# A change to a kernel

A Trainium2 kernel in raw Bass. Each change is traced through the code before it is run; then its result is given, and at the end why.

## The inputs

From the reference program:

~~~python
D_MODEL = 2048
BATCH = 1
SEQ = 256
DEPTH = 1
ATTN_WIDTH = D_MODEL // 2
HEAD_DIM_ATTN = 128
N_HEADS_ATTN = ATTN_WIDTH // HEAD_DIM_ATTN
DILATION_PATTERNS = ((128, 1), (512, 4), (2048, 16))
RET_WIDTH = D_MODEL // 2
N_HEADS_RET = 4
RET_V_DIM = RET_WIDTH // N_HEADS_RET
RET_QK_DIM = RET_V_DIM // 2
RET_CHUNK = 128
MIX_WIDTH = ATTN_WIDTH + RET_WIDTH
IN_SPLIT_SIZES = (ATTN_WIDTH, ATTN_WIDTH, ATTN_WIDTH, ATTN_WIDTH,
                  N_HEADS_RET * RET_QK_DIM, N_HEADS_RET * RET_QK_DIM, RET_WIDTH, RET_WIDTH)
IN_PROJ_WIDTH = sum(IN_SPLIT_SIZES)
IN_SPLIT_IDX = tuple(int(i) for i in np.cumsum(IN_SPLIT_SIZES)[:-1])
NORM_EPS = 1e-6
MASK_VALUE = -1e30
DEPTH_2 = 2
N_A = DEPTH_2 // 2
N_B = DEPTH_2 - N_A
A_QK_DIM = 128
A_V_DIM = 2 * A_QK_DIM
A_HEADS = D_MODEL // A_V_DIM
A_WIDTH = A_HEADS * A_V_DIM
B_HEAD_DIM = 128
B_HEADS = D_MODEL // B_HEAD_DIM
B_WIDTH = B_HEADS * B_HEAD_DIM
BLOCK = 128
NEG = -1e30
EPS = 1e-5
_drawn_inputs = setup_inputs
def setup_inputs(seed=0):
    out = dict(first_inputs(seed))
    for name, value in second_inputs(seed + 1).items():
        if name != "x":
            out[name + "_2"] = value
    return out
def setup_inputs(seed=0):
    import zlib
    import numpy as np
    out = dict(_drawn_inputs(seed))
    spreads = {}
    factors = {'norm_gain': 8.0,
     'b_ada': 3.62,
     'final_gain': 2.694,
     'b_mod_2': 5.839,
     'a_lam_k2_2': 8.0,
     'a_subln_g_2': 8.0,
     'kv_b_mod_2': 8.0}
    for name, (base, spread) in spreads.items():
        noise = np.random.default_rng([zlib.crc32(name.encode()), seed]).standard_normal(out[name].shape)
        drawn = base * np.exp(spread * noise) if base else spread * noise
        out[name] = __import__('jax').numpy.asarray(drawn.astype(out[name].dtype))
    for name, factor in factors.items():
        out[name] = (out[name] * factor).astype(out[name].dtype)
    return out
~~~

## The kernel

This version passes the check below. Parts that the changes do not touch are left out, as marked.

~~~python
import math
from contextlib import ExitStack
import numpy as np
import concourse.bass as bass
from concourse import mybir
F32 = mybir.dt.float32
F32R = mybir.dt.float32r
ALU = mybir.AluOpType
ACT = mybir.ActivationFunctionType
P = 128
D = 2048
SEQ = 256
TT = SEQ // P
KT = D // P
CHUNK = 512
# ... lines 16 to 18 left out
LEAD = 4
# ... lines 20 to 22 left out
TURNS = KT // 2
# ... lines 24 to 28 left out
WIDE = 256
# ... lines 30 to 81 left out
def rounds_at(pair, h):
# ... lines 83 to 85 left out
    if pair in TURN_ENDS and h == TURN_END_AT:
        return [(TURN_ENDS[pair], r) for r in range(GATED_ROUNDS, TURNS)]
# ... lines 88 to 145 left out
def two_blocks(nc, a, out):
# ... lines 147 to 169 left out
    with ExitStack() as ctx:
# ... lines 171 to 174 left out
        def sem(name):
            return ctx.enter_context(nc.semaphore(name))
        resid = sb("resid", [P, TT, D])
        act_hi = sb("act_hi", [P, KT, SEQ], F32R)
        act_lo = sb("act_lo", [P, KT, SEQ], F32R)
        area = sb("area", [P, 3, TT, D])
        Q, K, V = 0, 1, 2
        w_hi = sb("w_hi", [P, LEAD, STEP_KT, CHUNK], F32R)
        with nc.sbuf_tensor("raw", [P, SLOTS, STEP_KT, CHUNK], F32) as raw:
            pass
        w_lo = sb("w_lo", [P, SLOTS, STEP_KT, CHUNK], F32R)
        gw = sb("gw", [P, GEMV_RING, D])
        c_act = sb("c_act", [P, D])
# ... lines 188 to 203 left out
        squares = sb("squares", [P, WIDE])
# ... lines 205 to 212 left out
        subln = sb("subln", [P, WIDE])
        b_forget = sb("b_forget", [P, FOX_HEADS])
        decay = sb("decay", [P, 2 * RET_HEADS])
        ls = sb("ls", [P, 7, TT * FOX_HEADS])
        lam = sb("lam", [P, 8])
        side = sb("side", [P, 2, CHUNK])
        banks = [psum(f"bank{i}", [P, CHUNK]) for i in range(8)]
        acc_banks, t_bank, s_banks, o_bank = banks[0:4], banks[4], banks[5:7], banks[7]
        ident_landed = sem("ident_landed")
        vecs_landed = sem("vecs_landed")
        c_landed = [sem(f"c_landed{i}") for i in range(2)]
        smalls_landed = sem("smalls_landed")
        bias_first = sem("bias_first")
        x_landed = [sem(f"x_landed{tt}") for tt in range(TT)]
        raw_landed = [sem(f"raw_landed{i}") for i in range(SLOTS)]
        gw_landed = [sem(f"gw_landed{i}") for i in range(HEAD_RING)]
        rows_landed = sem("rows_landed")
        bias_landed = [sem(f"bias_landed{i}") for i in range(2)]
        stored = sem("stored")
        hi_ready = sem("hi_ready")
        lo_ready = sem("lo_ready")
        half_used = sem("half_used")
        parted = sem("parted")
        evacuated = sem("evacuated")
        gated = sem("gated")
        gate_stored = sem("gate_stored")
        gate_landed = sem("gate_landed")
# ... lines 240 to 247 stand in the diff
        head_hi = sem("head_hi")
        head_lo = sem("head_lo")
        summed = sem("summed")
        measured = sem("measured")
        gemv_used = sem("gemv_used")
        t_ready = sem("t_ready")
        t_free = sem("t_free")
        turned = sem("turned")
        turned_hi = sem("turned_hi")
        turned_lo = sem("turned_lo")
        shifted = sem("shifted")
        scored = sem("scored")
        maxed = sem("maxed")
        exped = sem("exped")
        mixed = sem("mixed")
        weighed = sem("weighed")
        finished = sem("finished")
        dve_chain = sem("dve_chain")
        consts_ready = sem("consts_ready")
        forget_split = sem("forget_split")
        forget_copied = sem("forget_copied")
        silu_ready = sem("silu_ready")
        xhat_ready = sem("xhat_ready")
        scales_ready = sem("scales_ready")
        sigmoid_to_act = sem("sigmoid_to_act")
        sigmoid_to_dve = sem("sigmoid_to_dve")
        lam_products = sem("lam_products")
# ... lines 275 to 291 left out
        def decay_table(h):
            return area[:, K, h // 2, 1024 + (h % 2) * 512:1024 + (h % 2) * 512 + 512]
# ... lines 294 to 297 left out
        def k_src(layer, u, tt):
            if is_ret(layer, u):
                c = q_cols(layer, u) + HEAD
                return area[:, Q, tt, c:c + HEAD]
            return area[:, K, tt, u * HEAD:(u + 1) * HEAD]
# ... lines 303 to 314 left out
        def row_of(v):
            return v.rearrange("(a n) -> a n", a=1).broadcast_to([P, v.shape[0]])
# ... lines 317 to 320 left out
        def gemv_slot(g):
# ... lines 322 to 324 left out
            else:
                dst = area[:, (K, V)[i - GEMV_RING], :, 1024:2048]
            return dst, gw_landed[i], 16 * sum(row_slot(f) == i for f in range(g + 1))
        def mod_at(g):
            return (g % 2, g // 2) if g < HEAD_TILES else (g // KT, g % KT)
        ret_qk = area[:, Q, :, 1024:2048].rearrange("p t (h c e) -> p t c h e", c=2, e=HEAD)
        def part(q, tt):
            if q in (6, 7):
                return area[:, K, tt, 1024 + (q - 6) * CHUNK:1024 + (q - 5) * CHUNK]
            which, col = (V, 1024 + (q - 8) * CHUNK) if q >= 8 else (q // 2, q % 2 * CHUNK)
            return area[:, which, tt, col:col + CHUNK]
        def part_scale(q):
            return QK_SCALE if q in (0, 1, 7) else 1.0
        def turn_bank(m, r):
            return banks[4 + r % TURN_BANKS]
        def row_places(layer):
            return (area[:, Q, 0], area[:, Q, 1]) if layer == 1 else (area[:, K, 1], area[:, V, 0])
        def root_at(layer, s):
            u = s - 3
            return u if 0 <= u < UNITS[layer] and is_normed(layer, u) else None
        def steps_of(pair, half):
            for layer in range(3):
                at = half + PAIR_STEPS * (pair - ATTENTION_PAIR[layer])
                if at in STEP_AT[layer]:
                    return layer, STEP_AT[layer][at]
            return None
        w_steps = a["t_steps"]
        MOD_SRC = ([(a["t_ada"], D * i) for i in range(3)] + [(a["t_mod0"], D * i) for i in range(3)]
                   + [(a["t_kv_mod"], D * i) for i in range(2)] + [(a["t_mod1"], D * i) for i in range(3)])
        SMALLS, SMALLS_AT = 12, 32
        gate_rows = nc.dram_tensor("gate_rows", (3, D), F32, kind="Internal").ap()
# ... lines 356 to 364 stand in the diff
                            (probs_t[:, 0], a["t_fwd"]), (probs_t[:, 1], a["t_bwd"]),
                            (probs[:, 512:512 + KT * FOX_HEADS], a["t_forget"]),
                            (subln[:], row_of(a["a_subln_g_2"][0])),
                            (b_forget[:], row_of(a["kv_b_f_2"])),
                            (probs[:, 0:128], row_of(a["a_lam_q1_2"][0])),
                            (probs[:, 128:256], row_of(a["a_lam_q2_2"][0])),
                            (probs[:, 256:384], row_of(a["a_lam_k1_2"][0])),
                            (probs[:, 384:512], row_of(a["a_lam_k2_2"][0])),
                            (neg_upto[:], a["t_neg_upto"]))[n]
                sp.dma_start(dst, src).then_inc(smalls_landed, 16)
            def load_step(row, j):
                sp.dma_start(raw[:, j % SLOTS].rearrange("p k n -> p (k n)"), w_steps[bass.ds(row, P), :]
                             ).then_inc(raw_landed[j % SLOTS], 16)
            for k in range(FRONT_STEPS):
                if k == 2:
                    sp.wait_ge(gw_landed[1], 16)
                if k < HEAD_STEPS:
                    wait(sp, lo_ready, k - LEAD + 1)
                wait(sp, half_used, k - SLOTS + 1)
                load_step(k * P, k)
                if 0 <= k - SMALLS_AT < SMALLS:
                    small_load(k - SMALLS_AT)
                if 0 <= k - SMALLS_AT - SMALLS < 2:
                    i = k - SMALLS_AT - SMALLS
                    sp.dma_start(bias[:, i], a["t_dil"][i]).then_inc(bias_first, 16)
            with sp.Fori(0, WEIGHT_CHUNKS) as i:
                for j in range(STEPS):
                    k = FRONT_STEPS + j
                    sp.wait_ge(half_used, i * STEPS + (k - SLOTS + 1))
                    load_step(i * (STEPS * P) + k * P, j)
            for n in range(2 * TT):
                tt, cols = n // 2, slice(n % 2 * D // 2, (n % 2 + 1) * D // 2)
                sp.wait_ge(resid_ready, 2 * TT + n + 1)
                sp.dma_start(out[0, tt * P:(tt + 1) * P, cols], resid[:, tt, cols]).then_inc(stored, 16)
# ... lines 399 to 404 stand in the diff
                if row_before(g) is not None:
                    pool.wait_ge(gemv_used, row_before(g) + 1)
                if g == 3 * KT + GEMV_RING - 1:
                    pool.wait_ge(gemv_used, 3 * KT)
                    pool.dma_start(c_act[:], row_of(a["c_2"][0])).then_inc(c_landed[1], 16)
                b, k = mod_at(g)
                src, row = MOD_SRC[b]
                pool.dma_start(dst, src[row + k * P:row + (k + 1) * P].rearrange("p (t n) -> p t n", t=TT)
                               ).then_inc(landed, 16)
                if b - 1 in GATES and k == GEMV_RING - 1:
                    store_gate(GATES.index(b - 1))
            def store_gate(layer):
                pool.wait_ge(mod_ready, GATES[layer] - 1)
                pool.dma_start(gate_rows[layer].rearrange("(p k) -> p k", p=P), mod[:, GATES[layer]]
                               ).then_inc(gate_stored, 16)
            def inverse_root(key):
                if key[0] == "head":
                    _, layer, u = key
                    n = HEAD_ROOTS[key]
                    pool.wait_ge(squared, TT * (n + 1))
                    nc.gpsimd.tensor_scalar(mean_sq[:], square_sums[:], 1.0 / WIDE, EPS if layer == 1 else NORM_EPS,
                                            ALU.mult, ALU.add).then_inc(meaned, 1)
                    pool.wait_ge(meaned, n + 1)
                elif key[0] == "x":
                    pool.wait_ge(consts_ready, 1)
                    pool.wait_ge(x_squared, TT)
                    nc.gpsimd.tensor_scalar(mean_sq[:], square_sums[:], 1.0 / D, NORM_EPS,
                                            ALU.mult, ALU.add).then_inc(x_meaned, 1)
                    pool.wait_ge(x_meaned, 1)
                elif key == ("norm", 2):
                    for tt in range(TT):
                        pool.wait_ge(var_ready, 2 + tt + 1)
                        nc.gpsimd.tensor_tensor(rstd[:, tt:tt + 1], mean_sq[:, tt:tt + 1], minus_half[:, tt:tt + 1],
                                                ALU.pow).then_inc(root_ready, 1)
                    return
                else:
                    pool.wait_ge(var_ready, key[1] + 1)
                nc.gpsimd.tensor_tensor(rstd[:], mean_sq[:], minus_half[:], ALU.pow).then_inc(root_ready, 1)
            def loads_after(pair):
                steps = gemv_steps(pair)
                for h in range(PAIR_STEPS):
                    for at, g in steps:
                        if h <= at < h + 1 and g + GEMV_RING < MODS * KT:
                            load(g + GEMV_RING)
                    if steps_of(pair, h):
# ... lines 450 to 456 stand in the diff
            pool.wait_ge(raw_landed[1], 16)
            for g in range(2, HEAD_TILES + GEMV_RING):
                load(g)
            for p in range(FIRST_PAIR, PAIRS):
                loads_after(p)
                if p == max(PAIR_TILES):
                    store_gate(2)
                if p - 1 in OUT_PAIR:
                    inverse_root(("norm", OUT_PAIR.index(p - 1)))
# ... lines 466 to 484 stand in the diff
                    pe.wait_ge(lo_ready, n + 1)
                    for c in range(2):
                        for tt in range(TT):
                            dst = banks[4 * half + 2 * c + tt][:]
                            hi = act_hi[:, kt, tt * P:(tt + 1) * P]
                            lo = act_lo[:, kt, tt * P:(tt + 1) * P]
                            nc.tensor.matmul(dst, hi, w_hi[:, n % LEAD, c], start=(kt == 0), stop=False)
                            nc.tensor.matmul(dst, hi, w_lo[:, n % SLOTS, c], start=False, stop=False)
                            last = nc.tensor.matmul(dst, lo, w_hi[:, n % LEAD, c], start=False,
                                                    stop=(kt == HALF_KT - 1))
                    last.then_inc(half_used, 1)
            def short(n):
                q, kt0, m, j = short_of(n)
                if j == 0 and kt0 == 0:
                    pe.wait_ge(parted, 2 * (m + 1) if m < 2 else 8 + 2 * (m - 1))
                elif j == 0 and m < 2:
                    pe.wait_ge(parted, 8 + 2 * (len(FIRST_ORDER) - 1 + m))
                elif j == 0:
                    pe.wait_ge(evacuated, 2 * (m - 1))
                if kt0 and m == 0:
                    pe.wait_ge(head_hi, kt0 + STEP_KT * (j + 1))
                    pe.wait_ge(head_lo, kt0 + STEP_KT * (j + 1))
                pe.wait_ge(lo_ready, n + 1)
                for k in range(STEP_KT):
                    kt = kt0 + STEP_KT * j + k
                    for tt in range(TT):
                        dst = acc_banks[2 * (m % 2) + tt][:]
                        hi = act_hi[:, kt, tt * P:(tt + 1) * P]
                        lo = act_lo[:, kt, tt * P:(tt + 1) * P]
                        nc.tensor.matmul(dst, hi, w_hi[:, n % LEAD, k], start=(kt == kt0), stop=False)
                        nc.tensor.matmul(dst, hi, w_lo[:, n % SLOTS, k], start=False, stop=False)
                        last = nc.tensor.matmul(dst, lo, w_hi[:, n % LEAD, k], start=False,
                                                stop=(kt == kt0 + HALF_KT - 1))
                last.then_inc(half_used, 1)
            def turn_round(m, src, r):
                wait(pe, turned_lo, TURNS * (m - 1) + (r - TURN_BANKS + 1 if r >= TURN_BANKS else 0))
# ... lines 521 to 537 left out
            def tile_products(c, j, k, tt):
# ... lines 539 to 542 left out
                nc.tensor.matmul(dst, hi, w_hi[:, j % LEAD, k], start=(kt == 0), stop=False)
                nc.tensor.matmul(dst, hi, w_lo[:, j % SLOTS, k], start=False, stop=False)
                return nc.tensor.matmul(dst, lo, w_hi[:, j % LEAD, k], start=False, stop=(kt == KT - 1))
            def last_pair():
                p = PAIRS - 1
                for h in range(PAIR_STEPS - LEAD):
                    half(0, p, h // STEPS, h % STEPS)
                for tt in range(TT):
                    for j in range(STEPS - LEAD, STEPS):
# ... lines 552 to 564 left out
            def turn_and_pair(m, src, t_used):
# ... lines 566 to 569 left out
                for c in range(2):
                    for j in range(STEPS):
                        if c == 0:
                            pe.wait_ge(turned_hi, TURNS * (m - 1) + j + 1)
                            pe.wait_ge(turned_lo, TURNS * (m - 1) + j + 1)
# ... lines 575 to 578 left out
            def turn_rounds(p, h):
                for m, r in rounds_at(p, h):
                    layer = {1: 0, 3: 1, 6: 2}.get(m)
                    if layer is None:
# ... lines 583 to 585 left out
                        turn_round(m, resid, r)
# ... lines 587 to 591 left out
                    pe.wait_ge(gated, 8 * layer + TT * (2 * r * P // CHUNK + 1))
                    turn_round(m, area[:, Q], r)
            def begun_pair(p):
                m = TURN_PAIR.index(p)
                for h in range(PAIR_STEPS):
                    if h < STEPS:
                        pe.wait_ge(turned_hi, TURNS * (m - 1) + h + 1)
                        pe.wait_ge(turned_lo, TURNS * (m - 1) + h + 1)
# ... lines 600 to 617 left out
            def scores_step(layer, s):
                units, u0 = UNITS[layer], UNIT0[layer]
                if s < units:
# ... lines 621 to 627 left out
                    for tt in range(TT):
                        nc.tensor.transpose(t_bank[:, tt * P:(tt + 1) * P], area[:, Q, tt, c:c + HEAD], ident[:])
# ... lines 630 to 656 left out
            def values_step(layer, s):
# ... lines 658 to 672 left out
                if 0 <= s - 3 < units and out_of(layer, s - 3) is not None:
# ... lines 674 to 676 left out
                    if layer == 1:
                        pe.wait_ge(evacuated, min(4 * 13 + 2 * (c // CHUNK + 1), 4 * 15))
# ... lines 679 to 687 left out
                    for tt in range(TT):
                        keys = TT if layer == 0 else tt + 1
                        for j in range(keys):
                            at = j * SEQ + tt * P if layer == 0 else (tt if j == 0 else 2) * P
                            last = nc.tensor.matmul(o_bank[:, tt * w:(tt + 1) * w], pt[:, at:at + P],
                                                    area[:, V, j, c:c + w], start=(j == 0), stop=(j == keys - 1))
# ... lines 694 to 716 left out
                        forget_turn()
            head()
            for n in range(HEAD_STEPS, PAIR_STEPS * ATTENTION_PAIR[0]):
                short(n)
            attention_pair(4)
            attention_pair(5)
            attention_pair(6)
            begun_pair(7)
            pairs(8, 1)
            pe.wait_ge(normed, TT)
            turn_and_pair(2, resid, T["end", 0])
            pairs(10, 4)
            attention_pair(14)
            attention_pair(15)
            attention_pair(16)
            begun_pair(17)
            pairs(18, 1)
            pe.wait_ge(normed, 2 * TT)
            turn_and_pair(4, resid, T["end", 1])
            pairs(20, 1)
            forget_pair()
            plain_pair(22)
            begun_pair(23)
            attention_pair(24)
            attention_pair(25)
            attention_pair(26)
            begun_pair(27)
# ... lines 744 to 750 stand in the diff
                act.wait_ge(raw_landed[j % SLOTS], landed)
                wait(act, half_used, half + (1 - LEAD))
                nc.scalar.copy(w_hi[:, b], raw[:, j % SLOTS]).then_inc(hi_ready, 1)
            def chunk_halves(i, scale, chunk, js):
                for j in js:
                    split_high(i * (STEPS * scale) + (STEPS * chunk + j), j,
                               i * (16 * scale) + 16 * (chunk + 1))
            def decay_powers(n):
                act.wait_ge(decay_ready, 1)
                act.wait_ge(head_lo, KT)
                wait(act, decay_used, n)
                nc.scalar.activation(side[:, 0], probs_t[:, 0], ACT.Exp, scale=decay[:, n:n + 1])
                nc.scalar.activation(side[:, 1], probs_t[:, 1], ACT.Exp,
                                     scale=decay[:, 4 + n:5 + n]).then_inc(decay_exped, 1)
            def keep(dst_of, scale):
                def copy_out(i, p0, c):
                    for tt in range(TT):
                        nc.scalar.activation(dst_of(i, p0, c, tt), acc_banks[2 * c + tt][:], ACT.Copy,
                                             scale=scale).then_inc(evacuated, 1)
                return copy_out
            def silu_gate(layer):
                def copy_out(i, p0, c):
                    for tt in range(TT):
                        wait(act, gated, i * 4 + (8 * layer + 4 * (p0 - GATE_PAIR[layer]) + 2 * c + tt - 1))
                        nc.scalar.activation(side[:, tt], acc_banks[2 * c + tt][:], ACT.Silu).then_inc(evacuated, 1)
                return copy_out
            def pair(i, p0, copy_out, last=False):
                for h in range(PAIR_STEPS):
                    c, j = h // STEPS, h % STEPS
                    static = isinstance(i, int)
                    step = steps_of(p0, h) if static else None
                    if step:
                        scores_step(*step)
                    if not (last and h >= PAIR_STEPS - LEAD):
                        chunk_halves(i, 2, 2 * p0 + (h + LEAD) // STEPS, [(h + LEAD) % STEPS])
                    if step:
# ... lines 787 to 793 stand in the diff
                        turn_rounds(p0, h)
                    if copy_out and j == STEPS - 1:
                        act.wait_ge(half_used, i * 16 + (16 * p0 + h + 1))
                        copy_out(i, p0, c)
            def turn_rounds(p, h):
                for m, r in rounds_at(p, h):
                    if m == 5:
                        act.wait_ge(scales_ready, 3)
                        turn_round(m, 3, r, mod[:, B_SHIFT])
                    else:
                        plain_round(m, r)
            def plain_round(m, r):
                act.wait_ge(turned, TURNS * (m - 1) + r + 1)
                nc.scalar.copy(act_hi[:, 2 * r:2 * r + 2], banks[4 + r % TURN_BANKS][:].rearrange(
                    "p (k t) -> p k t", k=2)).then_inc(turned_hi, 1)
            def turn_scaled(m, n, shift):
                act.wait_ge(scales_ready, n)
                for r in range(TURNS):
                    turn_round(m, n, r, shift)
            def turn_round(m, n, r, shift):
                act.wait_ge(turned, TURNS * (m - 1) + r + 1)
                for k in range(2):
                    kt = 2 * r + k
                    last = nc.scalar.activation(act_hi[:, kt], turn_bank(m, r)[:, k * SEQ:(k + 1) * SEQ],
                                                ACT.Identity, scale=scales[:, n, kt:kt + 1],
                                                bias=shift[:, kt:kt + 1])
                last.then_inc(turned_hi, 1)
            def gate_rows_of(layer):
                act.wait_ge(weighed, OUT0[layer] + OUTS[layer])
                act.wait_ge(gate_stored, 16 * (layer + 1))
                act.dma_start(area[:, K, 0], row_of(gate_rows[layer])).then_inc(gate_landed, 16)
            def norm_rows(layer):
                gain, shift = row_places(layer)
                if layer == 1:
                    act.wait_ge(turned, TURNS * 3)
                else:
                    act.wait_ge(weighed, OUT0[layer] + OUTS[layer])
                act.dma_start(gain, row_of(a["final_gain"] if layer == 0 else a["ln_g_2"][layer - 1])
                              ).then_inc(rows_landed, 16)
                if layer:
                    act.dma_start(shift, row_of(a["ln_b_2"][layer - 1])).then_inc(rows_landed, 16)
            def scores_step(layer, s):
                u0 = UNIT0[layer]
                if s < UNITS[layer]:
# ... lines 838 to 840 left out
                    nc.scalar.copy(qk_t[:, u % 2], t_bank[:]).then_inc(t_free, 1)
# ... lines 842 to 857 left out
                    if layer == 1 and u % 2 and u // 2 + 2 < DIFF_HEADS:
                        act.dma_start(bias[:, u // 2 % 2, 0:384], a["t_diff"][u // 2 + 2]
                                      ).then_inc(bias_landed[u // 2 % 2], 16)
            def values_step(layer, s):
                if has_probs(layer, s - 2):
                    u = s - 2
                    h, o0 = out_of(layer, u), OUT0[layer]
                    w = 512 if layer == 0 else 384
                    act.wait_ge(t_ready, T[("probs", layer, u)] + 1)
                    wait(act, weighed, o0 + h - 1 if h >= 2 else o0)
                    nc.scalar.copy(probs_t[:, h % 2, 0:w], t_bank[:, 0:w]).then_inc(t_free, 1)
                u = s - 3
                if 0 <= u < UNITS[layer] and is_normed(layer, u):
                    act.wait_ge(weighed, OUT0[layer] + out_of(layer, u) + 1)
                    for tt in range(TT):
                        wait(act, squared, TT * HEAD_ROOTS["head", layer, u] + tt)
                        nc.scalar.activation(squares[:],
                                             o_bank[:, tt * WIDE:(tt + 1) * WIDE], ACT.Square,
                                             accum_out=square_sums[:, tt:tt + 1]).then_inc(squared, 1)
            def first_bias(layer):
                act.wait_ge(maxed, 2 * (UNIT0[layer - 1] + UNITS[layer - 1]))
                if layer == 1:
                    for i in range(2):
                        act.dma_start(bias[:, i, 0:384], a["t_diff"][i]).then_inc(bias_landed[i], 16)
                else:
                    act.dma_start(bias[:, 0, 0:384], a["t_causal"]).then_inc(bias_landed[0], 16)
            def log_sigmoid(n, cols):
                act.wait_ge(sigmoid_to_act, 2 * n + 1)
# ... lines 886 to 899 stand in the diff
                act.wait_ge(head_scaled, kt + 1)
                src = area[:, Q, :, kt * P:(kt + 1) * P]
                scale, shift = scales[:, 0, kt:kt + 1], mod[:, ADA_SHIFT, kt:kt + 1]
                nc.scalar.activation(act_hi[:, kt].rearrange("p (t n) -> p t n", t=TT), src, ACT.Identity,
                                     scale=scale, bias=shift).then_inc(head_hi, 1)
# ... lines 905 to 926 stand in the diff
                for n in (2 * kt + LEAD, 2 * kt + LEAD + 1):
                    if n < HEAD_STEPS:
                        head_step(n)
            def keep_part(n):
                if n < HEAD_STEPS:
                    chunks = {HEAD_STEPS - 2: (0, 1), HEAD_STEPS - 1: (2, 3)}.get(n, ())
                else:
                    q, _, _, j = short_of(n)
                    chunks = (q,) if n < SECOND_AT and j == SHORT - 1 else ()
                for q in chunks:
                    act.wait_ge(half_used, n + 1)
                    if q == 8:
                        act.wait_ge(gemv_used, 3 * HEAD_RING)
                    if q == 6:
                        act.wait_ge(gemv_used, 3 * HEAD_RING - 1)
                    for tt in range(TT):
                        bank = (banks[2 * q + tt] if n < HEAD_STEPS
                                else acc_banks[2 * (FIRST_ORDER.index(q) % 2) + tt])
                        nc.scalar.activation(part(q, tt), bank[:], ACT.Copy, scale=part_scale(q)).then_inc(parted, 1)
            def front():
                for m in range(HEAD_STEPS, FRONT_STEPS + LEAD):
                    n = m - LEAD
                    at = divmod(n, PAIR_STEPS)
                    step = steps_of(*at)
                    if step:
                        scores_step(*step)
                    head_step(m)
# ... lines 954 to 967 left out
            def keep_at(which, first, scale=1.0, col=0):
                return keep(lambda i, p0, c, tt: area[:, which, tt, bass.ds(
                    i * (2 * CHUNK) + (col + (2 * (p0 - first) + c) * CHUNK), CHUNK)], scale)
# ... lines 971 to 982 left out
            two_pairs(9, keep_at(Q, 9, QK_SCALE))
# ... lines 984 to 997 left out
            pair(0, 23, keep_at(Q, 23, QK_SCALE))
            pair(0, 24, keep_at(Q, 23, QK_SCALE))
# ... lines 1000 to 1006 left out
        def _(dve):
# ... lines 1008 to 1012 left out
            def chunk_halves(i, scale, chunk, js):
                for j in js:
                    dve.wait_ge(hi_ready, i * (STEPS * scale) + (STEPS * chunk + j + 1))
                    nc.vector.tensor_tensor(w_lo[:, j % SLOTS], raw[:, j % SLOTS],
                                            w_hi[:, j % LEAD].bitcast(F32), ALU.subtract).then_inc(lo_ready, 1)
            def split_low(n):
                j = n % STEPS
                dve.wait_ge(hi_ready, n + 1)
                nc.vector.tensor_tensor(w_lo[:, j % SLOTS], raw[:, j % SLOTS], w_hi[:, j % LEAD].bitcast(F32),
                                        ALU.subtract).then_inc(lo_ready, 1)
            def gemv_step(g):
                b, k = mod_at(g)
                w, landed, count = gemv_slot(g)
                dve.wait_ge(silu_ready, 1 if b <= ADA_GATE else 2)
                dve.wait_ge(landed, count)
                nc.vector.tensor_tensor_reduce(out=w, in0=w, in1=c_act[:].rearrange("p (t n) -> p t n", t=TT),
                                               scale=1.0, scalar=0.0, op0=ALU.mult,
                                               op1=ALU.add, accum_out=products[:, b, k:k + 1]
                                               ).then_inc(gemv_used, 1)
            def head_finish(kt):
                dve.wait_ge(gemv_used, 2 * kt + 2)
                nc.vector.tensor_tensor(
                    mod[:, ADA_SHIFT:ADA_SCALE + 1, kt:kt + 1], products[:, ADA_SHIFT:ADA_SCALE + 1, kt:kt + 1],
                    vecs[:, VEC_BIAS:VEC_BIAS + 2 * KT].rearrange("p (b k) -> p b k", b=2)[:, :, kt:kt + 1],
                    ALU.add).then_inc(head_mod, 1)
                dve.wait_ge(head_mod, kt + 1)
                nc.vector.scalar_tensor_tensor(
                    out=scales[:, 0, kt:kt + 1], in0=mod[:, ADA_SCALE, kt:kt + 1], scalar=1.0,
                    in1=vecs[:, VEC_GAIN + kt:VEC_GAIN + kt + 1], op0=ALU.add, op1=ALU.mult).then_inc(head_scaled, 1)
            def head_low(kt):
                dve.wait_ge(head_hi, kt + 1)
# ... lines 1044 to 1053 stand in the diff
                                               scalar=0.0, op0=ALU.mult, op1=ALU.add,
                                               accum_out=square_sums[:, 1:2]).then_inc(x_squared, 1)
                dve.wait_ge(root_ready, 1)
                nc.vector.tensor_scalar(area[:, Q, 1], resid[:, 1], rstd[:, 1:2], None, ALU.mult
# ... lines 1058 to 1068 stand in the diff
                    split_low(2 * kt + 1)
                    if kt + 1 < HALF_KT:
                        gemv_step(2 * kt + 2)
                        gemv_step(2 * kt + 3)
                        head_finish(kt + 1)
            def add_part(n):
                q, kt0, place, j = short_of(n)
                if not kt0 or j < SHORT - 1:
                    return
                dve.wait_ge(half_used, n + 1)
                for tt in range(TT):
                    dst, bank = part(q, tt), acc_banks[2 * (place % 2) + tt][:]
                    first = part(q, tt)
                    if q in (6, 7):
                        dst = ret_qk[:, tt, q - 6]
                        first, bank = (a.rearrange("p (h e) -> p h e", e=HEAD) for a in (first, bank))
                    nc.vector.scalar_tensor_tensor(out=dst, in0=bank, scalar=part_scale(q), in1=first, op0=ALU.mult,
                                                   op1=ALU.add).then_inc(evacuated, 1)
            def front():
                for m in range(HEAD_STEPS, FRONT_STEPS + LEAD):
                    n = m - LEAD
                    p, h = divmod(n, PAIR_STEPS)
                    step = steps_of(p, h)
                    if step:
                        scores_step(*step)
                    split_low(m)
                    kt, late = divmod(m - HEAD_STEPS, 3)
                    if kt < HALF_KT and late < 2:
# ... lines 1097 to 1122 left out
            def gate_y(layer):
                heads = ((4, 8, 10, 12), (2, 4, 6, 8), (4, 8, 12, 16))[layer]
                def take(i, p0, c):
                    p1 = p0 - GATE_PAIR[layer]
                    dve.wait_ge(finished, OUT0[layer] + heads[2 * p1 + c])
                    for tt in range(TT):
                        y = area[:, Q, tt, bass.ds(i * (2 * CHUNK) + (2 * p1 + c) * CHUNK, CHUNK)]
# ... lines 1130 to 1132 left out
            def add_out(layer):
                first = OUT_PAIR[layer]
                alpha = 1.0 if layer == 0 else DN_ALPHA
                def take(i, p0, c):
                    col = i * (2 * CHUNK) + (2 * (p0 - first) + c) * CHUNK
                    dve.wait_ge(half_used, i * 16 + (16 * p0 + STEPS * (c + 1)))
                    dve.wait_ge(gate_landed, 16 * (layer + 1))
                    for tt in range(TT):
                        nc.vector.tensor_tensor(side[:, tt], acc_banks[2 * c + tt][:], area[:, K, 0, bass.ds(col, CHUNK)],
                                                ALU.mult).then_inc(evacuated, 1)
                    for tt in range(TT):
                        x = resid[:, tt, bass.ds(col, CHUNK)]
# ... lines 1145 to 1147 left out
                    for tt in range(TT):
                        dve.wait_ge(summed, i * 4 + (8 * layer + 4 * (p0 - first) + 2 * c + tt + 1))
                        nc.vector.bn_stats(stats[:, tt, 2 * (p0 - first) + c],
                                           resid[:, tt, bass.ds(col, CHUNK)]).then_inc(measured, 1)
                return take
            def last_out(i, p0, c):
# ... lines 1154 to 1157 left out
                half_row = [slice(n * D // 2, (n + 1) * D // 2) for n in range(2)]
                cols = slice(D - CHUNK, D)
                for tt in range(TT):
# ... lines 1161 to 1164 left out
                    nc.vector.tensor_tensor(side[:, tt], acc_banks[2 * c + tt][:], area[:, K, 0, cols], ALU.mult
                                            ).then_inc(evacuated, 1)
                    dve.wait_ge(evacuated, 4 * p0 + 2 * c + tt + 1)
                    nc.vector.scalar_tensor_tensor(out=resid[:, tt, cols], in0=resid[:, tt, cols], scalar=DN_ALPHA,
                                                   in1=side[:, tt], op0=ALU.mult, op1=ALU.add).then_inc(summed, 1)
                    dve.wait_ge(summed, 8 * 2 + 6 + tt + 1)
                    nc.vector.bn_stats(stats[:, tt, 3], resid[:, tt, cols]).then_inc(measured, 1)
# ... lines 1172 to 1176 left out
                    for x in half_row:
                        nc.vector.scalar_tensor_tensor(out=resid[:, tt, x], in0=resid[:, tt, x],
# ... lines 1179 to 1181 left out
                    for n, x in enumerate(half_row):
                        dve.wait_ge(normed, 2 * TT + 2 * tt + n + 1)
                        nc.vector.scalar_tensor_tensor(out=resid[:, tt, x], in0=resid[:, tt, x],
                                                       scalar=rstd[:, tt:tt + 1], in1=shift[:, x],
                                                       op0=ALU.mult, op1=ALU.add).then_inc(resid_ready, 1)
            def pair(p, take=None, last=False):
                gemv = gemv_steps(p)
                for h in range(PAIR_STEPS):
# ... lines 1190 to 1195 left out
                    if not (last and h >= PAIR_STEPS - LEAD):
                        chunk_halves(0, 2, 2 * p + (h + LEAD) // STEPS, [(h + LEAD) % STEPS])
# ... lines 1198 to 1217 left out
            def turn_scaled(m, n, shift, scale):
                shift = scale_turn(n, shift, scale)
                for r in range(TURNS):
# ... lines 1221 to 1238 left out
            def turn_round(m, n, r, shift):
                dve.wait_ge(turned_hi, TURNS * (m - 1) + r + 1)
# ... lines 1241 to 1246 left out
                dve.wait_ge(shifted, 2 * (TURNS * (n - 1) + r + 1))
# ... lines 1248 to 1255 left out
            def plain_round(m, r):
                dve.wait_ge(turned_hi, TURNS * (m - 1) + r + 1)
                nc.vector.tensor_tensor(act_lo[:, 2 * r:2 * r + 2],
                                        banks[4 + r % TURN_BANKS][:].rearrange("p (k t) -> p k t", k=2),
# ... lines 1260 to 1272 left out
            def norm(layer):
                measure(layer)
                dve.wait_ge(root_ready, ROOTS[("norm", layer)] + 1)
                for tt in range(TT):
                    x, r = resid[:, tt], rstd[:, tt:tt + 1]
# ... lines 1278 to 1282 left out
            def norm_row(layer, tt):
                gain, shift = row_places(layer)
                x = resid[:, tt]
# ... lines 1286 to 1298 left out
            def finish_normed(layer, u):
                c, w = head_cols(layer, u)
                dve.wait_ge(root_ready, ROOTS[("head", layer, u)] + 1)
                for tt in range(TT):
                    o, y, r = o_bank[:, tt * w:(tt + 1) * w], area[:, Q, tt, c:c + w], rstd[:, tt:tt + 1]
# ... lines 1304 to 1328 left out
            def finish_values(layer, u):
# ... lines 1330 to 1333 left out
                for tt in range(TT):
                    last = nc.vector.tensor_scalar(area[:, Q, tt, c:c + w], o_bank[:, tt * w:(tt + 1) * w],
# ... lines 1336 to 1448 left out
def weight_steps(inputs):
    w_in = np.asarray(inputs["w_in"])[0]
    out = np.empty((FRONT_STEPS + WEIGHT_CHUNKS * STEPS, P, STEP_KT * CHUNK), np.float32)
    head = w_in[:HALF_KT * P, :4 * CHUNK].reshape(HALF_KT, P, 2, 2 * CHUNK)
    out[:HEAD_STEPS] = head.transpose(0, 2, 1, 3).reshape(HEAD_STEPS, P, 2 * CHUNK)
    for n in range(HEAD_STEPS, FRONT_STEPS):
        q, kt0, _, j = short_of(n)
        row, col = (kt0 + STEP_KT * j) * P, q * CHUNK + (0 if q < 6 else 2 * D - 6 * CHUNK)
        step = w_in[row:row + STEP_KT * P, col:col + CHUNK].reshape(STEP_KT, P, CHUNK)
        out[n] = step.transpose(1, 0, 2).reshape(P, STEP_KT * CHUNK)
    at = FRONT_STEPS
    for name, col, chunks in WEIGHT_RUNS:
        w = np.asarray(inputs[name]).reshape(D, -1)[:, col:col + chunks * CHUNK]
        w = w.reshape(STEPS, STEP_KT, P, chunks, CHUNK).transpose(3, 0, 2, 1, 4)
        out[at:at + chunks * STEPS] = w.reshape(chunks * STEPS, P, STEP_KT * CHUNK)
        at += chunks * STEPS
    return out.reshape(-1, STEP_KT * CHUNK)
def laid_out(inputs):
    def gate_last(a):
        gate = a[..., 2 * D:].reshape(a.shape[:-1] + (P, KT)).swapaxes(-1, -2)
        return np.concatenate([a[..., :2 * D], gate.reshape(a.shape[:-1] + (D,))], axis=-1)
# ... lines 1470 to 1474 left out
    forget = np.asarray(inputs["kv_w_2"])[:, 2 * D:].reshape(KT, P, FOX_HEADS).transpose(1, 0, 2)
# ... lines 1476 to 1478 left out
def kernel(**inputs):
# ... lines 1480 to 1487 left out
    out = nc.dram_tensor("out_0", (1, SEQ, D), F32, kind="ExternalOutput").ap()
# ... lines 1489 to 1491 left out
~~~

## The check

Each version is built for the chip and then run in the instruction-level simulator with its race detector on. The run must end, and the outputs must be finite and agree with the reference within bounds. A version can fail by a data race, a semaphore race, a deadlock, NaN or inf, wrong values, a read of memory that it has not written, or a refusal by the build. The simulator fills memory that was never written with NaN and refuses most reads of bytes that still belong to an earlier tile. The race detector takes semaphore waits and drains, with what follows from them, as order. Queue order serves between TensorE's matmuls and transposes, except in the row-tile case below; on another engine it does not order a compute instruction's write after an earlier compute instruction's read, whatever the distance. It also counts as data races, when nothing orders them, two engines on one PSUM bank and 32-partition quadrant, reads included; two matmuls from different row tiles of one tiling mode into one bank and quadrant; and two Pool instructions in which different Q7 cores both read or both write the same 16 partitions, the cores being counted from each operand's start partition. A wait on an engine's compute instruction covers its earlier compute instructions. Most reads of SBUF or PSUM bytes last written under another tensor's name are refused, padding included.

## Change 1, to the kernel above

~~~diff
--- before.py
+++ after.py
@@ -240,8 +240,10 @@
         mod_ready = sem("mod_ready")
         tile_done = sem("tile_done")
         head_turned = sem("head_turned")
-        head_kept_act = sem("head_kept_act")
-        head_kept_dve = sem("head_kept_dve")
+        head_kept = sem("head_kept")
+        x_half_landed = sem("x_half_landed")
+        ones_ready = sem("ones_ready")
+        c_spread = sem("c_spread")
         head_mod = sem("head_mod")
         head_scaled = sem("head_scaled")
         head_shifted = sem("head_shifted")
@@ -356,9 +358,10 @@
         block = ctx.enter_context(nc.Block())
         @block.sync
         def _(sp):
+            sp.dma_start(c_act[0:1, :], a["c"]).then_inc(c_landed[0], 16)
             sp.dma_start(resid[:, 1], a["x"][0, P:2 * P]).then_inc(x_landed[1], 16)
-            sp.dma_start(c_act[:], row_of(a["c"][0])).then_inc(c_landed[0], 16)
             sp.dma_start(vecs[:], a["t_vecs"]).then_inc(vecs_landed, 16)
+            sp.wait_ge(x_landed[1], 16)
             def small_load(n):
                 dst, src = ((decay[:, 0:4], row_of(a["ret_decay_logit_f"][0])),
                             (decay[:, 4:8], row_of(a["ret_decay_logit_b"][0])),
@@ -399,6 +402,7 @@
             sp.wait_ge(stored, 16 * 2 * TT)
         @block.gpsimd
         def _(pool):
+            pool.memset(squares[0:1, 0:P], 1.0).then_inc(ones_ready, 1)
             pool.memset(minus_half[:], -0.5).then_inc(consts_ready, 1)
             def load(g):
                 dst, landed, _ = gemv_slot(g)
@@ -450,7 +454,7 @@
                         layer, s = steps_of(pair, h)
                         if root_at(layer, s) is not None:
                             inverse_root(("head", layer, root_at(layer, s)))
-            pool.wait_ge(x_landed[0], 16)
+            pool.wait_ge(x_half_landed, 16)
             load(0)
             load(1)
             inverse_root(("x",))
@@ -466,19 +470,26 @@
         @block.tensor
         def _(pe):
             def head():
+                pe.wait_ge(ones_ready, 1)
+                pe.wait_ge(c_landed[0], 16)
+                for n in range(D // CHUNK):
+                    nc.tensor.matmul(banks[4 + n][:], squares[0:1, 0:P], c_act[0:1, n * CHUNK:(n + 1) * CHUNK],
+                                     start=True, stop=True).then_inc(c_spread, 1)
                 pe.wait_ge(ident_landed, 16)
                 pe.wait_ge(xhat_ready, TT)
                 for r in range(TURNS):
+                    if r == 4:
+                        pe.wait_ge(silu_ready, 1)
                     for tt in range(TT):
                         for k in range(2):
                             kt = 2 * r + k
                             last = nc.tensor.transpose(banks[r][:, (2 * tt + k) * P:(2 * tt + k + 1) * P],
                                                        area[:, Q, tt, kt * P:(kt + 1) * P], ident[:])
                     last.then_inc(head_turned, 1)
-                pe.wait_ge(head_kept_act, TURNS // 2)
-                pe.wait_ge(head_kept_dve, TURNS // 2)
                 for n in range(HEAD_STEPS):
                     kt, half = n // 2, n % 2
+                    if n < 2:
+                        pe.wait_ge(head_kept, 4 * (n + 1))
                     if half == 0:
                         pe.wait_ge(head_hi, kt + 1)
                         pe.wait_ge(head_lo, kt + 1)
@@ -744,7 +755,9 @@
             last_pair()
         @block.scalar
         def _(act):
-            act.dma_start(resid[:, 0], a["x"][0, 0:P]).then_inc(x_landed[0], 16)
+            for n in range(2):
+                act.dma_start(resid[:, 0, n * D // 2:(n + 1) * D // 2], a["x"][0, 0:P, n * D // 2:(n + 1) * D // 2]
+                              ).then_inc(x_landed[0] if n else x_half_landed, 16)
             act.dma_start(ident[:], a["t_ident"]).then_inc(ident_landed, 16)
             def split_high(half, j, landed):
                 b = j % LEAD
@@ -787,7 +800,7 @@
                         exp_step(*step)
                         values_step(*step)
                     if static and (p0, h) == C_AT:
-                        silu_of_c(2)
+                        silu_of_c_2()
                     if static and (p0, h) == (FORGET_PAIR, FORGET_SIGMOID):
                         log_sigmoid(1, TT * FOX_HEADS)
                     if static:
@@ -886,14 +899,19 @@
                 nc.scalar.activation(ls[:, 2, 0:cols], ls[:, 1, 0:cols], ACT.Exp).then_inc(sigmoid_to_dve, 1)
                 act.wait_ge(sigmoid_to_act, 2 * n + 2)
                 nc.scalar.activation(ls[:, 4, 0:cols], ls[:, 3, 0:cols], ACT.Ln).then_inc(sigmoid_to_dve, 1)
-            def silu_of_c(n):
-                act.wait_ge(c_landed[n - 1], 16)
+            def silu_of_c():
+                act.wait_ge(c_spread, D // CHUNK)
+                for n in range(D // CHUNK):
+                    last = nc.scalar.activation(c_act[:, n * CHUNK:(n + 1) * CHUNK], banks[4 + n][:], ACT.Silu)
+                last.then_inc(silu_ready, 1)
+            def silu_of_c_2():
+                act.wait_ge(c_landed[1], 16)
                 nc.scalar.activation(c_act[:], c_act[:], ACT.Silu).then_inc(silu_ready, 1)
             def head_x():
+                act.wait_ge(x_half_landed, 16)
                 act.wait_ge(x_landed[0], 16)
                 nc.scalar.activation(area[:, Q, 0], resid[:, 0], ACT.Square,
                                      accum_out=square_sums[:, 0:1]).then_inc(x_squared, 1)
-                silu_of_c(1)
                 act.wait_ge(root_ready, 1)
                 nc.scalar.activation(area[:, Q, 0], resid[:, 0], ACT.Copy, scale=rstd[:, 0:1]).then_inc(xhat_ready, 1)
             def head_kt(kt):
@@ -905,22 +923,25 @@
                 wait(act, head_lo, kt - 1)
                 nc.scalar.activation(side[:, kt % 2, 0:SEQ].rearrange("p (t n) -> p t n", t=TT), src, ACT.Identity,
                                      scale=scale, bias=shift).then_inc(head_shifted, 1)
+            def head_keep(r):
+                act.wait_ge(head_turned, r + 1)
+                nc.scalar.copy(area[:, Q, :, 2 * r * P:2 * (r + 1) * P],
+                               banks[r][:].rearrange("p (t n) -> p t n", t=TT)).then_inc(head_kept, 1)
             def head_step(n):
                 split_high(n, n, 16 * (n // SLOTS + 1))
             act.wait_ge(consts_ready, 1)
             nc.scalar.activation(lam[:, 7:8], minus_half[:, 0:1], ACT.Silu)
+            silu_of_c()
             head_x()
-            for r in range(0, TURNS, 2):
-                act.wait_ge(head_turned, r + 1)
-                nc.scalar.copy(area[:, Q, :, 2 * r * P:2 * (r + 1) * P],
-                               banks[r][:].rearrange("p (t n) -> p t n", t=TT)).then_inc(head_kept_act, 1)
-            act.wait_ge(head_kept_act, TURNS // 2)
-            act.wait_ge(head_kept_dve, TURNS // 2)
+            for r in range(4):
+                head_keep(r)
             head_step(0)
-            head_step(1)
+            head_keep(4)
             head_kt(0)
-            head_step(2)
-            head_step(3)
+            for r in range(5, TURNS):
+                head_keep(r)
+            for n in range(1, LEAD):
+                head_step(n)
             for kt in range(HALF_KT):
                 if kt + 1 < HALF_KT:
                     head_kt(kt + 1)
@@ -1044,10 +1065,6 @@
                 dve.wait_ge(head_shifted, kt + 1)
                 nc.vector.tensor_tensor(act_lo[:, kt], side[:, kt % 2, 0:SEQ], act_hi[:, kt].bitcast(F32),
                                         ALU.subtract).then_inc(head_lo, 1)
-            def head_keep(r):
-                dve.wait_ge(head_turned, r + 1)
-                nc.vector.tensor_copy(area[:, Q, :, 2 * r * P:2 * (r + 1) * P],
-                                      banks[r][:].rearrange("p (t n) -> p t n", t=TT)).then_inc(head_kept_dve, 1)
             def head():
                 dve.wait_ge(x_landed[1], 16)
                 nc.vector.tensor_tensor_reduce(out=area[:, Q, 1], in0=resid[:, 1], in1=resid[:, 1], scale=1.0,
@@ -1058,11 +1075,8 @@
                                         ).then_inc(xhat_ready, 1)
                 dve.wait_ge(vecs_landed, 16)
                 gemv_step(0)
-                head_keep(1)
                 gemv_step(1)
                 head_finish(0)
-                for r in range(3, TURNS, 2):
-                    head_keep(r)
                 for kt in range(HALF_KT):
                     split_low(2 * kt)
                     head_low(kt)
~~~

### Trace

1. The diff, hunk by hunk.
 - Semaphores: `head_kept_act` and `head_kept_dve` go. `head_kept`, `x_half_landed`, `ones_ready` and `c_spread` come.
 - SP: `c` is loaded as one row into `c_act[0:1, :]`. A wait on `x_landed[1]` precedes the weights.
 - Pool: `squares[0:1, 0:P]` is set to 1.0. The first row loads are gated by `x_half_landed`.
 - PE: four one-row matmuls write banks 4 to 7. A `silu_ready` wait stands at `r == 4`, and the keep waits move into `n < 2`.
 - ACT DMA: `resid[:, 0]` arrives as two halves on two semaphores.
 - ACT: `silu_of_c` reads banks 4 to 7 and writes `c_act`. `silu_of_c_2` keeps the old form.
 - ACT: `head_keep(r)` now does all eight copies. The two own-side waits are removed, and the order is keeps 0-3, step 0, keep 4, `head_kt(0)`, keeps 5-7, steps 1-3.
 - DVE: its `head_keep` and the calls to it go.

2. Broadcast matmuls. `squares[0:1, 0:P]` gives K=1, M=128; `c_act[0:1, n*512:(n+1)*512]` gives K=1, N=512. The output is [128, 512] fp32, one 2 KiB bank, for n = 0..3 in banks 4..7. Both operands start at partition 0 of SBUF in F32. The value is 1.0*c with `start=True`, so stale bits do not matter. The ones come through `ones_ready` and the row through `c_landed[0]`, both waited by PE. Every byte read was written under its own name.

3. Does ACT overwrite row 0 of `c_act` while PE still reads it? `act.wait_ge(c_spread, D // CHUNK)` asks for 4, and each of four matmuls adds 1, so all reads are over. The same wait orders ACT after the row's DMA.

4. Could transposes land in banks 4 to 7 during the Silu reads? Rounds 0..3 use banks 0..3. Round 4 passes only after `pe.wait_ge(silu_ready, 1)`, attached to the last of the four Silu instructions. There is no bank conflict. DVE's first `gemv_step(0)` also waits `silu_ready` 1.

5. `squares` is next written in `values_step` by ACT, which has already waited on `c_spread`; this follows PE's read and, through it, Pool's memset. Both Pool memsets start at partition 0, so the cores' partition sets agree.

6. Half loads of x. n=0 raises `x_half_landed`, n=1 raises `x_landed[0]`, each to 16. `head_x` waits for both before reading the whole row. Pool needs only the first, and does not read `resid`. Each semaphore has one DMA in flight, so counts cannot mix.

7. Start-up cycle? SP loads steps 0 and 1, then waits `gw_landed[1]` at k=2. Pool loads 0 and 1 after the half of x, so that wait is met. Pool's `inverse_root(("x",))` needs `x_squared` 2, from ACT after Silu and from DVE. Silu needs PE's four matmuls, which precede the `xhat_ready` wait. No cycle appears.

8. PE after the transposes. Matmul step n=0 writes banks 0..3 and waits `head_kept` 4; n=1 writes banks 4..7 and waits 8. The keeps run in order 0..7 on ACT, so value 4 means banks 0..3 are copied and 8 means all are. PE at n=0 needs `head_hi` 1, which ACT gives after keep 4; keeps 5..7 need only `head_turned` 6..8, already issued. The handoff is complete.

9. `head_keep(r)` against PE reads: round r reads columns 2rP to 2(r+1)P of both token halves, and the copy overwrites exactly these after `head_turned` r+1. DVE's earlier write of `area[:, Q, 1]` is ordered through `xhat_ready` and PE.

10. Who orders `head_kt(0)` after the keeps? Keep 0 writes `area[:, Q, :, 0:256]`. `head_kt(0)` reads `area[:, Q, :, 0:128]`, twice. The old code had `act.wait_ge(head_kept_act, TURNS // 2)` and the DVE one in front; both are gone. ACT now never waits on `head_kept`.

11. Does another wait carry it? Between the two accesses ACT waits:
 - `head_turned` 2, 3, 4 and 5. PE's rounds wait `ident_landed`, `xhat_ready` and `silu_ready` only, all raised before keep 0.
 - `raw_landed[0]` in `head_step(0)`: SP's step 0 follows `x_landed[1]`. `wait(act, half_used, 1 - LEAD)` has a target of -3.
 - `head_scaled` 1: DVE's `head_finish(0)` comes after `gemv_step(0)` and `gemv_step(1)`, which wait `silu_ready`, `vecs_landed` and gw loads. DVE's first `hi_ready` wait is in `split_low(0)`, later.
 - `wait(act, head_lo, -1)` for kt=0 asks nothing.
 None follows from completion of keep 0.

12. Does queue order on ACT close it? The Trainium skill (VectorE: DVE Perf Modes) reports that a same-engine read after write without a semaphore can be stale, with a ScalarE accumulator used as the next op's `scale` among the cases; it also says one intervening DVE op removed it in that measurement. Here four or more ACT operations intervene, so stale silicon data is unlikely. The check, however, counts waits and drains as order and grants queue order to TensorE only. The surrounding code waits on its own engine's semaphores even at a distance, as in `wait(act, squared, TT * HEAD_ROOTS[...] + tt)` before rewriting `squares`, and `dve.wait_ge(summed, ...)` with another sum between. The read in `head_kt(0)` is thus unordered with keep 0's write.

13. Later tiles. `head_kt(1)` waits `head_scaled` 2, reached after DVE's `head_low(0)` waited `head_hi` 1, an ACT instruction behind keeps 0..4; columns 128:256 are covered. `head_kt(7)` reads keep 3's columns, covered likewise. Only kt=0 is bare.

14. Weighing. Values, bank handoffs, semaphore counts and progress all come out right. The one fault is the ACT read of `area[:, Q, :, 0:128]` after ACT's own copy with no wait, present on every schedule. The forecast is a data race report at `head_kt(0)`; the remaining doubt is whether the detector accepts a distant read after write on one engine.

Verdict before the run: it fails with a data race (chance of passing: 20 in 100).

### Result

The version failed with a data race.

~~~text
RaceCondition: Single-core race (core 0)
READ(area) without proper synchronization with prior op WRITE(area) which is Activation instruction #11, but this READ is only synchronized with Activation instructions through #10.
Prior Instruction I-7660 : ACT TensorCopy wait:S[head_turned]>=1 out=[dt.float32@area_set:[[12288, 128], [2048, 2], [1, 256]]] in=[dt.float32@bank0_set:[[512, 128], [1, 512]]]  update:S[head_kept]++1
Current Instruction I-7672 : ACT Activation wait:S[head_scaled]>=1 out=[dt.float32r@act_hi_set:[[4096, 128], [1, 256]]] in=[dt.float32@area_set:[[12288, 128], [2048, 2], [1, 128]], dt.float32@mod_set:[[176, 128], [1, 1]], dt.float32@scales_set:[[64, 128], [1, 1]], 0] func=ActivationFunctionType.Identity  update:S[head_hi]++1
~~~

## Why change 1 failed

Another version passed the same check. Against the failing version:

~~~diff
--- before.py
+++ after.py
@@ -916,6 +916,7 @@
                 nc.scalar.activation(area[:, Q, 0], resid[:, 0], ACT.Copy, scale=rstd[:, 0:1]).then_inc(xhat_ready, 1)
             def head_kt(kt):
                 act.wait_ge(head_scaled, kt + 1)
+                act.wait_ge(head_kept, kt // 2 + 1)
                 src = area[:, Q, :, kt * P:(kt + 1) * P]
                 scale, shift = scales[:, 0, kt:kt + 1], mod[:, ADA_SHIFT, kt:kt + 1]
                 nc.scalar.activation(act_hi[:, kt].rearrange("p (t n) -> p t n", t=TT), src, ACT.Identity,
~~~

`head_keep(0)` copies bank 0 into `area[:, Q, :, 0:256]`. This is I-7660, with `head_turned` >= 1 and `head_kept`++. `head_kt(0)` then reads `area[:, Q, :, 0:128]`. This is I-7672, whose only wait is `head_scaled` >= 1. Both run on ACT.

The original kernel had the same read in `head_kt`, protected by `act.wait_ge(head_kept_act, TURNS // 2)` and its DVE twin, which stood before `head_step(0)`. The change removed both, and only PE waits on `head_kept`.

Nothing else carries keep 0's completion. `head_scaled` 1 comes from DVE work that needs `silu_ready`, `vecs_landed` and row loads. PE's transposes need nothing later than the two `xhat_ready` increments and `silu_ready`. So ACT is known complete only through #10, while the write is #11.

The deciding rule: an ACT read of ACT-written bytes needs a wait or an explicit drain that covers the write. The repair's `act.wait_ge(head_kept, kt // 2 + 1)` asks for 1 at `kt` = 0, which is keep 0's own increment. That is a real completion order, so it is a cure.

Harm on a chip is unclear and not run. The VectorE page measured stale same-engine reads, a ScalarE case among them, but one intervening DVE op removed them. Here five ACT instructions lie between: keeps 1 to 3, the `w_hi` copy and keep 4. The pages give no ScalarE figure at that distance.

The trace in hindsight. The forecast was right. Step 10 found the missing wait, and step 11 decided the case by showing that no other wait carries keep 0; the message names the same pair. The result settles the doubt left in steps 12 and 14: the checker does object to a distant read after write on ACT. Step 13's claim that later tiles are covered is sound on the printed waits, though the message reports only the first pair. Step 5 rested partly on left-out lines for the claim about the next write of `squares`.

To carry over. When copies move from two engines to one and their completion waits are dropped, check each later read on the copying engine itself: a wait given to PE does not cover ACT, so find a wait or an explicit drain on that engine that covers the copy.
